# A change to a kernel

A Trainium2 kernel in Tile. Each change is traced through the code before it is run; then its result is given, and at the end why.

## The inputs

From the reference program:

~~~python
D_MODEL = 1024
BATCH = 1
SEQ = 256
DEPTH = 2
N_META = 16
HEAD_DIM = 64
N_Q_HEADS = 8
N_KV_HEADS = 2
GROUP = N_Q_HEADS // N_KV_HEADS
ATTN_WIDTH = N_Q_HEADS * HEAD_DIM
KV_WIDTH = N_KV_HEADS * HEAD_DIM
WINDOW = 128
BLOCK = 128
CONV_CH = D_MODEL // 2
CONV_WIDTH = 31
N_BUCKETS = 32
MAX_DISTANCE = 128
D_FF = 2816
N_EXPERTS = 8
TOP_K = 2
D_EXPERT = 1408
N_DENSE = (DEPTH + 1) // 2
N_MOE = DEPTH // 2
ALPHA = (2 * DEPTH) ** 0.25
BETA = (8 * DEPTH) ** -0.25
LN_EPS = 1e-5
Q_END = ATTN_WIDTH
K_END = Q_END + KV_WIDTH
V_END = K_END + KV_WIDTH
GLU_END = V_END + 2 * CONV_CH
GA_END = GLU_END + D_MODEL
GC_END = GA_END + D_MODEL
IN_WIDTH = GC_END
GRID_W = 64
CTX_LEN = 256
N_MIXERS = 2
N_HEADS = 16
HEAD_DIM_2 = D_MODEL // N_HEADS
NA_KH = 8
NA_KW = 16
NA_QCB = NA_KW
NA_KCB = 2 * NA_KW
WA_KV_HEADS = 4
WA_GROUPS = N_HEADS // WA_KV_HEADS
WA_WINDOW = 128
WA_BLOCK = 128
FFN_RES = 0.5
ROPE_BASE = 10000.0
N_MOD = 9
ALPHA_2 = (2 * DEPTH) ** 0.25
NEG_INF = -1e30
def setup_inputs(seed=0):
    out = dict(first_inputs(seed))
    for name, value in second_inputs(seed + 1).items():
        if name != "x":
            out[name + "_2"] = value
    return out
def setup_inputs(seed=0):
    import zlib
    import numpy as np
    out = dict(_drawn_inputs(seed))
    spreads = {}
    factors = {'conv_b': 4.659,
     'conv_ln_g': 14.112,
     'conv_ln_b': 26.286,
     'sinks': 23.664,
     'ctx_2': 121.39,
     'b_mod_2': 7.934,
     'na_rpb_2': 64.0,
     'wa_sinks_2': 143.894,
     'rel_bias': 2.817,
     'c_ctx_2': 3.21}
    for name, (base, spread) in spreads.items():
        noise = np.random.default_rng([zlib.crc32(name.encode()), seed]).standard_normal(out[name].shape)
        drawn = base * np.exp(spread * noise) if base else spread * noise
        out[name] = __import__('jax').numpy.asarray(drawn.astype(out[name].dtype))
    for name, factor in factors.items():
        out[name] = (out[name] * factor).astype(out[name].dtype)
    return out
~~~

## The kernel

This version passes the check below. Parts that the changes do not touch are left out, as marked.

~~~python
import functools
import itertools
import math
from contextlib import ExitStack, contextmanager, nullcontext
import numpy as np
import concourse.bass as bass
import concourse.tile as tile
from concourse import mybir
from concourse._compat import with_exitstack
from concourse.masks import make_identity
F32 = mybir.dt.float32
F32R = mybir.dt.float32r
# ... lines 13 to 15 left out
OP = mybir.AluOpType
PSUM = bass.MemoryType.PSUM
AX = mybir.AxisListType.X
P = 128
D = 1024
KD = D // P
SEQ = 256
N_META = 16
L = N_META + SEQ
CTX = 256
W2 = SEQ + CTX
LAT, CT = N_META, L
# ... lines 28 to 45 left out
PAR = [("emb_ln_g", D), ("emb_ln_b", D), ("ln1_g", 2 * D), ("ln1_b", 2 * D), ("ln2_g", 2 * D), ("ln2_b", 2 * D),
       ("conv_b", 2 * CONV_CH), ("conv_ln_g", 2 * CONV_CH), ("conv_ln_b", 2 * CONV_CH), ("c_2", D), ("c_ctx_2", D),
       ("ln_g_2", 6 * D), ("ln_b_2", 6 * D)]
# ... lines 49 to 110 left out
class Net:
    def __init__(self, ctx, tc, a):
        self.tc, self.nc, self.a = tc, tc.nc, a
        self.cp = ctx.enter_context(tc.tile_pool(name="const", bufs=1))
        self.raws = ctx.enter_context(tc.tile_pool(name="raws", bufs=1))
# ... lines 116 to 118 left out
    xtb = 3
# ... lines 120 to 123 left out
    def pool(self, name, **kw):
        return self.tc.tile_pool(name=name, bufs=1, reuse_waits="tile", **kw)
    @contextmanager
    def weights(self, parts):
        with ExitStack() as es:
            if parts > 2:
                wx = es.enter_context(self.pool("wx"))
                self.turns = itertools.cycle([(self.wp, 2), (wx, parts - 2)] + [(self.wp, 2)] * (parts == 3))
            else:
                self.turns = itertools.cycle([(self.wp, 2)])
            yield
    def unit(self, src, kc, ncol):
        nc = self.nc
        raw = self.raws.tile([P, kc, ncol], F32, name="raw", tag="raw", bufs=4)
        nc.sync.dma_start(out=raw, in_=src)
        wp, bufs = next(self.turns)
        w = wp.tile([P, 2, kc, ncol], F32R, name="wt", tag="wt", bufs=bufs)
        nc.scalar.activation(w[:, 0], raw, AF.Copy)
        nc.vector.tensor_sub(w[:, 1], raw, w[:, 0])
        return w[:, 0], w[:, 1]
    def wslice(self, w, k0, kc, c0, n):
        return w[k0 * P:(k0 + kc) * P, c0:c0 + n].rearrange("(k p) n -> p k n", p=P)
    def mm_ps(self):
        return self.pm.tile([P, 512], F32, name="mm", tag="mm", bufs=self.nmm)
    def tr_ps(self):
        return self.ps.tile([P, 512], F32, name="tr", tag="tr", bufs=2)
    def x_ps(self, tag, bufs=1):
        return self.px.tile([P, 512], F32, name=tag, tag=tag, bufs=bufs)
    def back_ps(self):
        return self.x_ps(*next(self.backs)) if self.backs else self.tr_ps()
# ... lines 154 to 160 left out
    def main_banks(self, n):
        self.nmm = n
        with self.pool(f"mm{n}", space=PSUM) as self.pm:
            yield
    @contextmanager
    def banks(self, name):
        with self.pool(name, space=PSUM) as self.px:
            yield
# ... lines 169 to 174 left out
        pt = self.mm_ps()
# ... lines 176 to 180 left out
    def linear(self, w, col0, ncols, u, c0, n, evac, kc=KD, step=256):
        for c in range(0, ncols, step):
            nn = min(step, ncols - c)
            wt = self.unit(self.wslice(w, 0, kc, col0 + c, nn), kc, nn)
            for m in range(nn // P):
                evac(c // P + m, self.prod(wt, m, u, c0, n, kc))
            self.fill()
    def split(self, src, hi, lo, scale=1.0):
        nc = self.nc
        nc.scalar.activation(hi, src, AF.Copy, scale=scale)
        if scale == 1.0:
            nc.vector.tensor_sub(lo, src, hi)
        else:
            nc.vector.scalar_tensor_tensor(lo, src, scale, hi, op0=OP.mult, op1=OP.subtract)
    def stats(self, src, n, f):
        st = self.ln.tile([P, 2, 6], F32, name="st", tag="st", bufs=4)
# ... lines 197 to 199 left out
    def moments(self, st, n, f):
        nc = self.nc
        mv = self.ln.tile([P, 3], F32, name="mv", tag="mv", bufs=4)
        nc.vector.bn_aggr(out=mv[:n, 0:2], in_=st[:n, :f // 512].rearrange("p a b -> p (a b)"))
        nc.vector.tensor_scalar(mv[:n, 1:2], mv[:n, 1:2], EPS, None, op0=OP.add)
        nc.gpsimd.tensor_tensor(mv[:n, 2:3], mv[:n, 1:2], self.mhalf[:n], op=OP.pow)
        return mv
    def center(self, xt, mv, n, f):
        nc = self.nc
        nc.vector.tensor_scalar(xt[:n, :f], xt[:n, :f], mv[:n, 0:1], mv[:n, 2:3],
                                op0=OP.subtract, op1=OP.mult)
    def to_tokens(self, r, cols, n, kc):
        nc = self.nc
        xt = self.ln.tile([P, kc * P], F32, name="xt", tag="xt", bufs=self.xtb)
        pts = []
        for h in range(kc // 4):
            pt = self.tr_ps()
            for k in range(4):
                nc.tensor.transpose(pt[:n, k * P:(k + 1) * P], r[:, 4 * h + k, cols:cols + n], self.ident)
            nc.scalar.activation(xt[:n, h * 512:(h + 1) * 512], pt[:n], AF.Copy)
            pts.append(pt)
        st = self.stats(lambda i: pts[i][:n], n, kc * P)
        self.center(xt, self.moments(st, n, kc * P), n, kc * P)
        return xt
    def to_features(self, xs, toks, kc, evac, later=None):
# ... lines 225 to 227 left out
        for k in range(kc):
# ... lines 229 to 231 left out
            for (t0, n), xt in zip(toks, xs):
                self.nc.tensor.transpose(pt[:, o + t0 - b0:o + t0 - b0 + n], xt[:n, k * P:(k + 1) * P],
# ... lines 234 to 245 left out
    def affine_out(self, g, b, ga, ba, u, ra, c0, n):
        nc = self.nc
        sl = slice(c0, c0 + n)
        def evac(k, pt):
            t = self.ln.tile([P, 272], F32, name="ut", tag="ut", bufs=2)[:, :n]
# ... lines 251 to 253 left out
        def later(k, pt):
            if k % 3 == 2:
                nc.vector.tensor_scalar(ra[:, k, sl], pt, ga[:, k:k + 1], ba[:, k:k + 1], op0=OP.mult, op1=OP.add)
# ... lines 257 to 259 left out
    def consts(self):
        self.ident = self.cp.tile([P, P], F32, name="ident")
        make_identity(self.nc, self.ident)
        self.mhalf = self.cp.tile([P, 1], F32, name="mhalf")
        self.nc.vector.memset(self.mhalf, -0.5)
    def params(self):
        nc, cp, a = self.nc, self.cp, self.a
# ... lines 267 to 270 left out
        self.cols = cp.tile([P, n], F32, name="cols")
        self.colsA = cp.tile([P, n], F32, name="colsA")
        nc.sync.dma_start(out=self.cols, in_=a["par"])
        self.sk1 = cp.tile([P, 2, NH1], F32, name="sk1")
        nc.scalar.dma_start(out=self.sk1.rearrange("p a b -> p (a b)"),
                            in_=bass.AP(tensor=a["sinks"].tensor, offset=a["sinks"].offset, ap=[[0, P], [1, 16]]))
        self.sk2 = cp.tile([P, NH2], F32, name="sk2")
        nc.scalar.dma_start(out=self.sk2,
                            in_=bass.AP(tensor=a["wa_sinks_2"].tensor, offset=a["wa_sinks_2"].offset, ap=[[0, P], [1, 16]]))
    def scaled_params(self, pool):
        nc, a = self.nc, self.a
        hc = self.cp.tile([P, 2, 2, KC], F32, name="hc")
        self.half = hc
        for i in range(2):
            for j, nm in enumerate(("conv_ln_g", "conv_ln_b")):
                nc.vector.tensor_scalar(hc[:, i, j], self.col(nm, 4 * i, 4), 0.5, None, op0=OP.mult)
        self.dw = pool.tile([P, 2, KC, CONV_W], F32, name="dw")
        dw = self.dw.rearrange("p i k j -> p (i k j)")
        nc.sync.dma_start(out=dw, in_=a["taps"])
        nc.vector.tensor_scalar(dw, dw, 0.5, None, op0=OP.mult)
    def col(self, name, i=0, n=KD, scaled=False):
        c = self.at[name] + i
        return (self.colsA if scaled else self.cols)[:, c:c + n]
    def silu_c(self):
        nc, cp, tc = self.nc, self.cp, self.tc
        s = cp.tile([P, KD, 32], F32, name="csilu")
        nc.vector.memset(s, 0.0)
        for t, nm in enumerate(("c_2", "c_ctx_2")):
            th = cp.tile([P, KD], F32, name=f"ct{t}")
            nc.scalar.activation(th, self.col(nm), AF.Tanh, scale=0.5)
            nc.vector.scalar_tensor_tensor(th, th, 1.0, self.col(nm), op0=OP.add, op1=OP.mult)
# ... lines 302 to 307 stand in the diff
        QW = 1536
        for qd in range(NMOD * D // QW):
            pt = self.wm_ps()
            for k in range(KD):
                raw = pool.tile([P, QW], F32, name="wm", tag="wm", bufs=self.nwm)
                nc.sync.dma_start(out=raw, in_=a["w_mod_2"][i, k * P:(k + 1) * P, qd * QW:(qd + 1) * QW])
                for j in range(4):
                    nc.tensor.matmul(pt[32 * j:32 * j + 32, :384], s[:, k, :], raw[:, j * 384:(j + 1) * 384],
                                     start=k == 0, stop=k == KD - 1, tile_position=(0, 32 * j))
                if k < KD - 1:
                    yield
            ev = pool.tile([P, 384], F32, name="wme", tag="wme", bufs=2)
            nc.scalar.activation(ev, pt[:, :384], AF.Copy)
            for t in range(2):
# ... lines 322 to 327 stand in the diff
        rows = pool.tile([P, D], F32, name="mrow", tag="xt", bufs=self.xtb)
        rows = rows[:72, :3 * P].rearrange("r (t c) -> r t c", c=P)
        nc.gpsimd.dma_start(out=rows[:, 0:2], in_=md[i].rearrange("t (r c) -> r t c", c=P))
        nc.gpsimd.dma_start(out=rows[:, 2], in_=a["b_mod_2"][i].rearrange("(r c) -> r c", c=P))
        pt = self.tr_ps()
        for t in range(2):
            nc.vector.tensor_add(rows[:, t], rows[:, t], rows[:, 2])
            nc.tensor.transpose(pt[:, t * P:t * P + 72], rows[:, t], self.ident[:72, :72])
        for t in range(2):
            nc.vector.tensor_copy(self.mod[:, i, t], pt[:, t * P:t * P + 72])
    mods = None
    def fill(self, n=1):
        for _ in range(n):
            if self.mods is not None and next(self.mods, self) is self:
                self.mods = None
    def mcol(self, i, t, j):
        return self.mod[:, i, t, j * KD:(j + 1) * KD]
    def modulated(self, i, t, js, g, b, nm):
        nc = self.nc
        G = self.cp.tile([P, KD], F32, name=f"G{nm}")
        B = self.cp.tile([P, KD], F32, name=f"B{nm}")
        sh, sc = self.mcol(i, t, js), self.mcol(i, t, js + 1)
        if g is None:
            nc.vector.tensor_scalar(G, sc, 1.0, None, op0=OP.add)
            return G, sh
        nc.vector.scalar_tensor_tensor(G, sc, 1.0, g, op0=OP.add, op1=OP.mult)
        nc.vector.scalar_tensor_tensor(B, sc, 1.0, b, op0=OP.add, op1=OP.mult)
        nc.vector.tensor_add(B, B, sh)
        return G, B
    def bias1_in(self, bp):
        nc, a = self.nc, self.a
        self.bias_in = []
        for nm, src, shape in (("oh", "onehot", [N_BUCKETS, WB]), ("rb", "rel_bias", [N_BUCKETS, NH1]),
                               ("mask1", "mask1", [P, 432])):
            t = bp.tile(shape, F32, name=nm)
            nc.scalar.dma_start(out=t, in_=a[src])
            self.bias_in.append(t)
    def bias1(self, pool, bp):
        nc, a, tc = self.nc, self.a, self.tc
        oh, rb, mask = self.bias_in
        B = pool.tile([P, NH1, 432], F32, name="bias1")
        pt = self.tr_ps()
# ... lines 370 to 383 left out
    def embed(self):
# ... lines 385 to 387 left out
        for i, (t0, n) in enumerate(TOK1):
            xt = self.ln.tile([P, D], F32, name="xt", tag="xt", bufs=self.xtb)
            nc.sync.dma_start(out=xt[:n], in_=a["meta_tokens"] if i == 0 else x[:, i - 1])
            xs.append(xt)
# ... lines 392 to 394 left out
        for (t0, n), xt in zip(TOK1, xs):
            mv = self.moments(self.stats(lambda i: xt[:n, i * 512:(i + 1) * 512], n, D), n, D)
            todo.append((xt, mv, n, D))
            if len(todo) > 1:
                self.center(*todo.pop(0))
        nc.vector.tensor_scalar(self.colsA, self.cols, ALPHA, None, op0=OP.mult)
        self.center(*todo.pop(0))
        return xs
    def attention1(self, i, pool, q, kT, vtok, B, o):
        nc = self.nc
        tiles = [(0, 16, 16, 0), (16, 128, 144, 16), (144, 128, 272, 160)]
        for q0, n, nk, b0 in tiles[i:]:
            for g in range(NKV1):
                S, m, rs = [], pool.tile([P, 4], F32, name="m1", tag="m1", bufs=2), \
                    pool.tile([P, 8], F32, name="rs1", tag="rs1", bufs=2)
                for hh in range(4):
# ... lines 411 to 414 left out
                    nc.tensor.matmul(sp[:n, :nk], q[po:po + HD, h // 2, q0:q0 + n], kT[po:po + HD, var, :nk],
                                     start=True, stop=True)
                    sb = pool.tile([P, L], F32, name="sb", tag="sb", bufs=6)
                    nc.vector.tensor_tensor_reduce(out=sb[:n, :nk], in0=sp[:n, :nk], in1=B[:n, h, b0:b0 + nk],
                                                   scale=1.0, scalar=self.sk1[:n, i, h:h + 1], op0=OP.add,
# ... lines 420 to 423 left out
                nc.vector.tensor_scalar(m[:n], m[:n], -1.0, None, op0=OP.mult)
# ... lines 425 to 430 left out
                pm = self.tr_ps()
                nch = (nk - 16) // P
                pts = []
                for hh in range(4):
                    nc.vector.tensor_scalar(S[hh][:n, :nk], S[hh][:n, :nk], rs[:n, 4 + hh:5 + hh], None, op0=OP.mult)
# ... lines 436 to 438 left out
                if nch:
                    for hh in range(4):
                        pb = self.tr_ps()
# ... lines 442 to 445 left out
                        nc.scalar.activation(PTb[:, :nch].rearrange("p a b -> p (a b)"), pb[:, :nch * P], AF.Copy)
                        pts.append(PTb)
                for hp in range(2):
# ... lines 449 to 457 left out
                    self.split(po_[:, :n], o[0][:, 2 * g + hp, q0:q0 + n], o[1][:, 2 * g + hp, q0:q0 + n])
                self.fill()
    def mixer1(self, i, pool, hA, u, B):
# ... lines 461 to 464 left out
        q, acc = hA[:, 0:4, CT:CT + L], hA[:, 4:8, CT:CT + L]
# ... lines 466 to 468 left out
        def kv_evac(m, pt):
            if m == 0:
                nc.scalar.activation(kT[:, 0], pt, AF.Copy)
                nc.vector.tensor_copy(kT[0:HD, 1], pt[HD:P])
                nc.vector.tensor_copy(kT[HD:P, 1], pt[0:HD])
            else:
                nc.scalar.activation(vT, pt, AF.Copy)
                tp = self.tr_ps()
# ... lines 477 to 482 left out
        for c in range(2):
            def val_evac(m, pt):
                nc.scalar.activation(hp[:, 2 * c + m, PAD:], pt, AF.Copy)
            def gate_evac(m, pt):
# ... lines 487 to 489 left out
                nc.vector.scalar_tensor_tensor(h, th, 1.0, h, op0=OP.add, op1=OP.mult)
# ... lines 491 to 493 left out
        def q_evac(m, pt):
            nc.scalar.activation(q[:, m, c0:c0 + n], pt, AF.Copy, scale=HD ** -0.5)
# ... lines 496 to 499 left out
        for s in range(2):
            def g_evac(m, pt):
                nc.scalar.activation(gt[s][:, m, c0:c0 + n], pt, AF.Tanh, scale=0.5)
            self.linear(w, 1792 + s * D, D, u, c0, n, g_evac)
        for k in range(KC):
            ac = acc[:, k, c0:c0 + n]
            nc.vector.tensor_scalar(ac, hp[:, k, c0:c0 + n], self.dw[:, i, k, 0:1], self.col("conv_b", 4 * i + k, 1),
                                    op0=OP.mult, op1=OP.add)
            for j in range(1, CONV_W):
                nc.vector.scalar_tensor_tensor(ac, hp[:, k, c0 + j:c0 + j + n], self.dw[:, i, k, j:j + 1], ac,
                                               op0=OP.mult, op1=OP.add)
        cT = [self.V[0][:, 4 * s:4 * s + 4, CT:CT + L] for s in range(2)]
        def conv_evac(k, pt):
# ... lines 513 to 515 left out
            nc.vector.tensor_scalar(y, pt, self.col("conv_ln_g", 4 * i + k, 1), self.col("conv_ln_b", 4 * i + k, 1),
                                    op0=OP.mult, op1=OP.add)
            nc.vector.scalar_tensor_tensor(y, th, 1.0, y, op0=OP.add, op1=OP.mult)
            self.split(y, cT[0][:, k, c0:c0 + n], cT[1][:, k, c0:c0 + n], scale=0.5)
        self.norm(acc, c0, toks, conv_evac, kc=KC)
        mix = self.V
        def pa_evac(m, pt):
            g = gt[0][:, m, c0:c0 + n]
            nc.vector.scalar_tensor_tensor(g, g, 1.0, pt, op0=OP.add, op1=OP.mult)
        def pc_evac(m, pt):
            ga, g = gt[0][:, m, c0:c0 + n], gt[1][:, m, c0:c0 + n]
            nc.vector.scalar_tensor_tensor(g, g, 1.0, pt, op0=OP.add, op1=OP.mult)
            nc.vector.tensor_add(g, g, ga)
            self.split(g, mix[0][:, m, c0:c0 + n], mix[1][:, m, c0:c0 + n], scale=0.5)
        self.linear(a["w_attn_proj"][i], 0, D, o, c0, n, pa_evac, kc=4, step=512)
        self.linear(a["w_conv_proj"][i], 0, D, cT, c0, n, pc_evac, kc=4, step=512)
# ... lines 532 to 534 left out
        self.linear(a["w_out"][i], 0, D, mix, c0, n, r_evac)
    def swiglu(self, pool, wa, ca, wv, cv, wd, u, c0, n, out_evac, parts=PARTS, scale_by=None, hbufs=10):
        nc = self.nc
        for pi, (f0, fn) in enumerate(parts):
            hid = []
            for c in range(0, fn, 2):
                m2 = min(2, fn - c)
                ua = self.unit(self.wslice(wa, 0, KD, ca + (f0 + c) * P, m2 * P), KD, m2 * P)
                uv = self.unit(self.wslice(wv, 0, KD, cv + (f0 + c) * P, m2 * P), KD, m2 * P)
# ... lines 544 to 555 left out
                self.fill(1 + (c == 2))
            for c in range(0, D, 256):
                wt = self.unit(self.wslice(wd, f0, fn, c, 256), fn, 256)
# ... lines 559 to 564 left out
                self.fill()
# ... lines 566 to 570 left out
    def route(self, pool, rp, h32):
# ... lines 572 to 589 left out
        pt = self.mm_ps()
# ... lines 591 to 594 left out
        pt = self.mm_ps()
# ... lines 596 to 606 left out
        pt = self.tr_ps()
# ... lines 608 to 610 left out
        pc = self.tr_ps()
# ... lines 612 to 614 left out
        nc.vector.tensor_scalar(pos[:, :, :NE], msk, -1.0e4, 1.0e4, op0=OP.mult, op1=OP.add)
# ... lines 616 to 618 left out
        nc.vector.tensor_scalar(g[:, :, 2:3], g[:, :, 1:2], 1.0, None, op0=OP.add)
        nc.vector.reciprocal(g[:, :, 2:3], g[:, :, 2:3])
        nc.vector.tensor_mul(g[:, :, 3:4], g[:, :, 1:2], g[:, :, 2:3])
        for t in range(2):
            for s in range(2):
                nc.vector.tensor_scalar(tw[:, t, s], tw[:, t, s], g[:, t, 2 + s:3 + s], None, op0=OP.mult)
# ... lines 625 to 633 left out
        nc.vector.tensor_reduce(rank, big, axis=AX, op=OP.add)
        for j in range(3):
            nc.vector.scalar_tensor_tensor(sel[:, j], rank, float(j), ov, op0=OP.is_equal, op1=OP.mult)
        for x in (pos, wgt):
# ... lines 638 to 640 left out
            nc.vector.tensor_reduce(x[:, :, NE:], pr, axis=AX, op=OP.add)
# ... lines 642 to 644 left out
        nc.vector.tensor_reduce(ix, sel, axis=AX, op=OP.add)
# ... lines 646 to 648 left out
    def moe(self, pool, xs, h32, hA):
        nc = self.nc
        rows = []
        for j, nm in enumerate(("ln1_g", "ln1_b")):
            ap = self.a[nm]
            rows.append(pool.tile([P, D], F32, name=f"r{nm}", tag=f"y{j}", bufs=2))
            nc.gpsimd.dma_start(out=rows[j], in_=bass.AP(tensor=ap.tensor, offset=ap.offset + D, ap=[[0, P], [1, D]]))
        with self.pool("route") as rp:
            pos, wgt, over = self.route(pool, rp, h32)
        xh = pool.tile([P, 2, D], F32R, name="xh")
        xl = pool.tile([P, 2, D], F32R, name="xl")
        for t in range(2):
            nc.vector.tensor_mul(xs[t], xs[t], rows[0])
            nc.vector.tensor_add(xs[t], xs[t], rows[1])
            self.split(xs[t], xh[:, t], xl[:, t])
        self.identr = pool.tile([P, P], F32R, name="identr")
        nc.vector.tensor_copy(self.identr, self.ident)
        args = (pool, pos, wgt, xh, xl)
        es = [nc.values_load(over[0:1, j:j + 1], engines=[mybir.EngineType.SP], min_val=0, max_val=NE - 1)
              for j in range(3)]
        n = nc.values_load(over[0:1, 3:4], min_val=0, max_val=3)
        runs = [[(e, 0), (e + 1, 0)] for e in range(0, NE, 2)] + [[(NE, P), (NE + 1, P)]]
        cur, late = self.dispatch(*args, runs[0]), None
        for j in range(NE // 2):
            ys = [self.expert(pool, 2 * j, cur, 0, late)]
            nxt = self.dispatch(*args, runs[j + 1]) if j < 3 else None
            ys.append(self.expert(pool, 2 * j + 1, cur, 1, None))
            late = functools.partial(self.combine, hA, ys, cur)
# ... lines 677 to 682 stand in the diff
        late()
        with self.tc.If(n > 1):
            ys = [self.expert(pool, es[j], cur, j, None) for j in range(2)]
            self.combine(hA, ys, cur)
        with self.tc.If(n == 1):
            self.combine(hA, [self.expert(pool, es[0], cur, 0, None)], cur)
        with self.tc.If(n > 2):
            cur = self.dispatch(*args, [(NE + 2, P)])
            self.combine(hA, [self.expert(pool, es[2], cur, 0, None)], cur)
    def dispatch(self, pool, pos, wgt, xh, xl, todo):
        nc = self.nc
        perm = pool.tile([P, 2, 2, P], F32R, name="perm", tag="perm", bufs=2)
        permT = pool.tile([P, 2, SEQ], F32R, name="permT", tag="permT", bufs=2)
        ws = pool.tile([P, 2], F32, name="ws", tag="ws", bufs=2)
        for i in range(2):
            e, s0 = todo[min(i, len(todo) - 1)]
            for t in range(2):
                nc.vector.tensor_scalar(perm[:, t, i], self.slots[:, s0 // P], pos[:, t, e:e + 1], None,
                                        op0=OP.is_equal)
        c0 = CT if todo[0][0] in (0, 4) else LAT
        u = [x[:, :, c0:c0 + 2 * P] for x in self.V]
        for k in range(0, KD, 2):
            for i, x in enumerate((xh, xl)):
                pt = self.x_ps("ga", 2)
                for j in range(2):
# ... lines 708 to 713 left out
                else:
                    nc.scalar.activation(dst, src, AF.Copy)
# ... lines 716 to 721 left out
        for i in range(len(todo)):
# ... lines 723 to 725 left out
            nc.scalar.activation(permT[:, i], pt.bitcast(F32), AF.Copy)
        return u, permT, ws
    def expert(self, pool, e, cur, s, late):
# ... lines 729 to 732 left out
        for c in range(0, D_EXP, 512):
# ... lines 734 to 742 left out
            pt = self.tr_ps()
# ... lines 744 to 747 left out
        y = [pool.tile([P, D], F32R, name=f"y{i}", tag=f"y{i}", bufs=2) for i in range(2)]
        for c in range(0, D, 512):
            pt = self.x_ps("pg", 1) if c else self.x_ps("pu", 1)
            self.by_slots(a["moe_w_down"], e, hT[0], hT[1], D_EXP // P, c, 512, pt)
            nc.scalar.activation(y[0][:, c:c + 512], pt, AF.Copy, scale=ws[:, s:s + 1])
            nc.vector.scalar_tensor_tensor(y[1][:, c:c + 512], pt, ws[:, s:s + 1], y[0][:, c:c + 512],
                                           op0=OP.mult, op1=OP.subtract)
# ... lines 755 to 766 left out
    def by_slots(self, w, e, uh, ul, kc, c, cn, pt):
        nc = self.nc
        for k0 in range(0, kc, 4):
            kn = min(4, kc - k0)
            src = w[0, bass.ds(e, 1), k0 * P:(k0 + kn) * P, c:c + cn].rearrange("e (k p) n -> p (e k) n", p=P)
            hi, lo = self.unit(src, kn, cn)
            for k in range(kn):
                first, last = k0 + k == 0, k0 + k == kc - 1
                nc.tensor.matmul(pt[:, :cn], uh[:, k0 + k], hi[:, k], start=first, stop=False)
                nc.tensor.matmul(pt[:, :cn], ul[:, k0 + k], hi[:, k], start=False, stop=False)
                nc.tensor.matmul(pt[:, :cn], uh[:, k0 + k], lo[:, k], start=False, stop=last)
    def ffn2(self, i, j, hA, n, after, order=(0, 1)):
# ... lines 779 to 782 left out
        for t in range(len(gs)):
            g = self.cp.tile([P, KD], F32, name=f"fg{i}{j}{t}")
            nc.vector.tensor_scalar(g, self.mcol(i, t, 2 + 6 * j), FFN_RES, None, op0=OP.mult)
            gates.append(g)
        def evac(m, pt, g):
            for t, (c0, cn) in enumerate(gs):
                if g[0] <= c0 < g[0] + g[1]:
                    r = hA[:, m, c0:c0 + cn]
                    nc.vector.scalar_tensor_tensor(r, pt[:, c0 - g[0]:c0 - g[0] + cn], gates[t][:, m:m + 1], r,
                                                   op0=OP.mult, op1=OP.add)
        def up(hid, ua, uv, g):
            sl = slice(g[0], g[0] + g[1])
            for m in range(2):
                pa = self.prod(ua, m, self.U, *g, KD)
                pv = self.prod(uv, m, self.U, *g, KD)
                t = pool.tile([P, n], F32, name="sl", tag="sl", bufs=2)[:, :g[1]]
                nc.scalar.activation(t, pa, AF.Silu)
                nc.vector.tensor_mul(t, t, pv)
                self.split(t, hid[m][0][:, sl], hid[m][1][:, sl])
        def down(hid, wt, c, g):
            for m in range(wt[0].shape[-1] // P):
                pt = self.mm_ps()[:, :g[1]]
                for k, (hh, hl) in enumerate(hid):
                    self.mm3(pt, wt[0][:, k, m * P:(m + 1) * P], wt[1][:, k, m * P:(m + 1) * P],
                             hh[:, g[0]:g[0] + g[1]], hl[:, g[0]:g[0] + g[1]], k == 0, k == len(hid) - 1)
                evac(c // P + m, pt, g)
        with self.pool("ffn") as pool:
            for pi, (f0, fn) in enumerate(PARTS2):
                hid = [[pool.tile([P, n], F32R, name=nm, tag=nm, bufs=8) for nm in ("hh", "hl")] for _ in range(fn)]
                todo = []
                for c in range(0, fn, 2):
                    ua = self.unit(self.wslice(w, 0, KD, (f0 + c) * P, 256), KD, 256)
                    uv = self.unit(self.wslice(w, 0, KD, D_FF + (f0 + c) * P, 256), KD, 256)
                    todo.append((c, ua, uv))
                    if pi == c == 0 and len(gs) == 2:
                        continue
                    for g in ([gs[x] for x in order] if len(todo) == 2 else [(0, n)]):
# ... lines 820 to 830 stand in the diff
                        after(gi)
    def ln2(self, i, j, hA, nxt):
        g, b = self.col("ln_g_2", (3 * i + j) * KD), self.col("ln_b_2", (3 * i + j) * KD)
        ga, ba = (self.col(nm, (3 * i + j) * KD, scaled=True) for nm in ("ln_g_2", "ln_b_2"))
        def f(t):
            G, B = self.modulated(nxt[0], t, nxt[1], g, b, f"{i}{j}{t}")
            c0 = t * SEQ
            self.norm(hA, c0, TOK2, self.affine_out(G, B, ga, ba, self.U, hA, c0, SEQ))
        return f
    def stack_q(self, dst, src, scale=1.0):
        nc = self.nc
        nc.scalar.activation(dst[0:HD], src, AF.Copy, scale=scale)
        nc.vector.scalar_tensor_tensor(dst[HD:P], src, scale, dst[0:HD], op0=OP.mult, op1=OP.subtract)
    def stack_k(self, kh, kl, src):
        nc = self.nc
        nc.scalar.activation(kh[0:HD], src, AF.Copy)
        nc.scalar.activation(kh[HD:P], src, AF.Copy)
        nc.vector.tensor_sub(kl[0:HD], src, kh[0:HD])
        nc.vector.tensor_copy(kl[HD:P], kl[0:HD].bitcast(F32))
    def scores(self, pool, it):
        nc = self.nc
        q, kh, kl, bias, init = it["q"], it["kh"], it["kl"], it["bias"], it["init"]
        nk = kh.shape[-1]
        sp = self.s_ps()
        nc.tensor.matmul(sp[:, :nk], q, kh, start=True, stop=False)
# ... lines 856 to 861 left out
        else:
# ... lines 863 to 865 left out
            nc.vector.tensor_tensor_reduce(out=sp[:, :nb], in0=sp[:, :nb], in1=bias, scale=1.0, scalar=init,
                                           op0=OP.add, op1=OP.min, accum_out=m)
# ... lines 868 to 873 left out
        self.norm_eng.tensor_scalar(Pt[:, :nk], Pt[:, :nk], rs, None, op0=OP.mult)
        return Pt
    def turn(self, it, Pt, i):
        nc = self.nc
        nch = it["kh"].shape[-1] // P
        tp = self.tr_ps()
# ... lines 880 to 885 left out
        else:
            nc.scalar.activation(dst, src, AF.Copy)
# ... lines 888 to 892 left out
    def attend(self, pool, items, fill):
        n = len(items)
        Pt = {}
        for i in range(n + 5):
# ... lines 897 to 912 left out
            if i < n - 1:
                fill(i)
    def mixer_out(self, i, w_o, hA, n, after):
        nc = self.nc
        def evac(m, pt, g):
            for t, (c0, cn) in enumerate(halves(n)):
                if g[0] <= c0 < g[0] + g[1]:
                    r = hA[:, m, c0:c0 + cn]
                    nc.vector.scalar_tensor_tensor(r, pt[:, c0 - g[0]:c0 - g[0] + cn], self.mcol(i, t, 5)[:, m:m + 1], r,
                                                   op0=OP.mult, op1=OP.add)
        wts = [(c, self.unit(self.wslice(w_o, 0, KD, c, 256), KD, 256)) for c in range(0, D, 256)]
# ... lines 924 to 940 left out
    def interleave(self, gens, length):
# ... lines 942 to 946 left out
        def fill(j, rest):
            if j < len(gens):
                n = -(-left[j] // rest)
                left[j] -= n
                for _ in itertools.islice(gens[j], n):
                    pass
        return need, fill
    def units(self, srcs):
        ahead = None
        for src, kc, ncol in srcs:
            w, ahead = ahead, self.unit(src, kc, ncol)
            if w is not None:
                yield w
        yield ahead
    def prod_steps(self, w, m, u, c0, n, evac):
        pt = self.mm_ps()[:, :n]
        for k in range(KD):
# ... lines 964 to 967 left out
            yield
    def token_steps(self, wt, u, t, out):
        nc = self.nc
        pt = self.mm_ps()[:, :256]
        for k in range(KD):
# ... lines 973 to 976 left out
            if k == KD - 1:
                nc.scalar.activation(out, pt, AF.Copy)
            if k % 2:
                yield
    def na(self, i):
# ... lines 982 to 984 left out
        with self.pool("na") as pool, self.tc.manual_schedule(engines={mybir.EngineType.PE}):
# ... lines 986 to 988 left out
            wu = self.units([(self.wslice(w, 0, KD, s * D + g4 * 256, 256), KD, 256)
                             for g4 in range(4) for s in range(3)])
            st = {}
            def products(g4):
# ... lines 993 to 998 left out
                for c0, cn in gs:
                    for m in range(2):
# ... lines 1001 to 1004 left out
                        yield from self.prod_steps(wq, m, self.U, c0, cn, q_evac)
                wk = next(wu)
                for c0, cn in gs:
                    for m in range(2):
# ... lines 1009 to 1013 left out
                        yield from self.prod_steps(wk, m, self.U, c0, cn, k_evac)
                wv = next(wu)
                for t in range(4):
                    yield from self.token_steps(wv, self.U, t, vt[:, t])
            need, fill = self.interleave([products(g4) for g4 in range(4)], 48)
# ... lines 1019 to 1029 left out
            def pair(p):
# ... lines 1031 to 1052 left out
                def done():
                    po = mine[-1]["po"]
                    if p < 6:
                        nc.scalar.activation(o32[:, p], po, AF.Copy)
# ... lines 1057 to 1066 left out
            self.attend(pool, items, lambda i: fill(i // 16 + 1, 16 - i % 16))
            for hq in range(6):
                self.split(o32[:, hq], self.U[0][:, hq], self.U[1][:, hq])
    def wa(self, i):
# ... lines 1071 to 1073 left out
        with self.pool("wa") as pool, self.tc.manual_schedule(engines={mybir.EngineType.PE}):
# ... lines 1075 to 1081 left out
            nc.vector.tensor_scalar(nsk, self.sk2, -1.0, None, op0=OP.mult)
# ... lines 1083 to 1085 left out
            def roped(pt, scale, put):
                x = pool.tile([P, SEQ], F32, name="rx", tag="rx", bufs=3)
                nc.scalar.activation(x, pt, AF.Copy, scale=scale)
                yield
                yield
                rp = self.tr_ps()
# ... lines 1092 to 1097 left out
            wu = self.units([(self.wslice(w, 0, KD, c, 256), KD, 256) for c in (DQ, DQ + DKV, 0, 256, 512, 768)])
            qs = {}
            def beside(steps, others):
                for _ in steps:
                    next(others, None)
                    yield
                for _ in others:
                    yield
            def products():
                wk = next(wu)
                side = iter(())
                for c0, cn in halves(W2):
                    for m in range(2):
# ... lines 1111 to 1115 left out
                        yield from beside(self.prod_steps(wk, m, self.U, c0, cn, put if c0 else got.append), side)
                        side = iter(()) if c0 else roped(got[0], 1.0, put)
                wv = next(wu)
                for t in range(4):
                    yield from self.token_steps(wv, self.U, t, vt[:, t])
            def queries(g4):
# ... lines 1122 to 1124 left out
                for m in range(2):
# ... lines 1126 to 1131 left out
                    yield from beside(self.prod_steps(wq, m, self.U, 0, SEQ, got.append), side)
                    side = roped(got[0], -HD ** -0.5, put)
                yield from side
            need, fill = self.interleave([products()] + [queries(g4) for g4 in range(4)], 18)
            items = []
            def pair(p):
# ... lines 1138 to 1149 left out
                def done():
                    po = mine[-1]["po"][:, :SEQ]
                    if p < 6:
                        nc.scalar.activation(o32[:, p], po, AF.Copy)
# ... lines 1154 to 1163 left out
            self.attend(pool, items, lambda i: fill(i // 8 + 2, 8 - i % 8))
            for hq in range(6):
                self.split(o32[:, hq], self.U[0][:, hq, 0:SEQ], self.U[1][:, hq, 0:SEQ])
    def final(self, hA, out):
        nc, a = self.nc, self.a
        off = (3 * 1 + 2) * D
        gb = []
        for nm in ("ln_g_2", "ln_b_2"):
            t = self.ln.tile([P, D], F32, name=f"row_{nm}")
            nc.scalar.dma_start(out=t, in_=bass.AP(tensor=a[nm].tensor, offset=a[nm].offset + off, ap=[[0, P], [1, D]]))
            gb.append(t)
        todo = []
        for t0, n in TOK2:
            pts = []
            for h in range(2):
                pt = self.back_ps() if t0 else self.tr_ps()
                for k in range(4):
                    nc.tensor.transpose(pt[:, k * P:(k + 1) * P], hA[:, 4 * h + k, t0:t0 + n], self.ident)
                pts.append(pt)
            todo.append((t0, pts, self.moments(self.stats(lambda i: pts[i], n, D), n, D)))
        for t0, pts, mv in todo:
            xt = self.ln.tile([P, D], F32, name="xt", tag="xt", bufs=self.xtb)
            for h in range(2):
                sl = slice(512 * h, 512 * h + 512)
                nc.vector.scalar_tensor_tensor(xt[:, sl], pts[h], mv[:, 0:1], gb[0][:, sl], op0=OP.subtract, op1=OP.mult)
                nc.vector.scalar_tensor_tensor(xt[:, sl], xt[:, sl], mv[:, 2:3], gb[1][:, sl], op0=OP.mult, op1=OP.add)
                nc.sync.dma_start(out=out[0, t0:t0 + P, sl], in_=xt[:, sl])
    def run(self, out):
        a = self.a
        self.consts()
        with ExitStack() as es:
            hA = self.block1(es)
            h2 = hA[:, :, LAT:LAT + W2]
            self.xtb = 3
            self.U = [x[:, :, LAT:LAT + W2] for x in self.V]
            with self.ffn_phase(4):
# ... lines 1200 to 1211 stand in the diff
                self.wa(1)
            with self.ffn_phase(4):
                self.mixer_out(1, a["wa_w_o_2"][0], h2, SEQ, self.ln2(1, 1, h2, (1, 6)))
                self.ffn2(1, 1, h2, SEQ, lambda t: None)
                self.final(h2, out)
    @contextmanager
    def ffn_phase(self, parts):
        with self.weights(parts), self.main_banks(3), self.banks("pf"), self.pool("ln2", side="right") as self.ln:
            self.lag, self.backs = 4, itertools.repeat(("tb", 3))
            yield
            self.lag, self.backs = 0, None
    def block1(self, es):
        nc, a = self.nc, self.a
        self.act = es.enter_context(self.pool("act", side="right"))
        hA = self.act.tile([P, KD, WID], F32, name="hA")
        u = self.V = [self.act.tile([P, KD, WID], F32R, name=f"u{s}") for s in range(2)]
        with ExitStack() as e1:
            e1.enter_context(self.main_banks(2))
            with ExitStack() as e2:
                e2.enter_context(self.banks("px1"))
                self.backs, self.lag = itertools.cycle([("sc", 2), ("sc", 2), ("pv", 1)]), 1
                bpool = e2.enter_context(self.pool("bias", side="right"))
                mp = e2.enter_context(self.pool("modw", side="right"))
                with self.weights(2):
                    with self.pool("ln") as self.ln:
                        with self.pool("bprep", side="right") as bp, self.tc.manual_schedule(engines=FIRST):
                            self.bias1_in(bp)
                            xs = self.embed()
                            self.to_features(xs, TOK1, KD, *self.affine_out(*self.ln_cols("emb_ln", 0), u, hA, 0, L))
# ... lines 1241 to 1249 stand in the diff
                    self.fill(4)
                    with self.pool("ffn1") as pool:
                        self.swiglu(pool, a["ffn_w_gate"][0], 0, a["ffn_w_up"][0], 0, a["ffn_w_down"][0],
                                    u, 0, L, self.add_evac(hA, 0, L))
# ... lines 1254 to 1260 stand in the diff
                self.fill(96)
            self.backs = itertools.cycle([("pg", 1), ("pu", 1), ("ga", 2), ("ga", 2)])
            g, b, ga, ba = self.ln_cols("ln1", 1)
            with self.weights(3), self.pool("moe") as pool, self.banks("pm"):
                h32 = hA[:, :, CT:CT + SEQ]
                def h_evac(k, pt):
                    nc.vector.tensor_scalar(h32[:, k], pt, g[:, k:k + 1], b[:, k:k + 1],
                                            op0=OP.mult, op1=OP.add)
                    nc.scalar.activation(hA[:, k, LAT:CT], pt, AF.Identity, scale=ga[:, k:k + 1],
                                         bias=ba[:, k:k + 1])
                self.xtb = 2
                with self.pool("ln", side="right") as self.ln:
                    xs = self.norm(hA, LAT, TOK2, h_evac)
                    self.backs, self.lag = None, 0
                    self.moe(pool, xs, h32, hA)
        return hA
    def enter_ctx(self, hA):
        nc = self.nc
        ctxp = self.a["ctx_2"].rearrange("b (t p) d -> p (b t) d", p=P)
        xs = []
        for t in range(2):
            xt = self.ln.tile([P, D], F32, name="xc", tag="xt", bufs=self.xtb)
            nc.sync.dma_start(out=xt, in_=ctxp[:, t])
            xs.append(xt)
        G, B = self.modulated(0, 1, 0, None, None, "in1")
        ev = self.affine_out(G, B, None, None, self.V, None, CT, CTX)
# ... lines 1287 to 1293 stand in the diff
def kernel_body(ctx: ExitStack, tc: tile.TileContext, a, out):
    Net(ctx, tc, a).run(out)
_INS = ["x", "meta_tokens", "rel_bias", "w_in",
        "sinks", "w_attn_proj", "w_conv_proj", "w_out", "ln1_g", "ln1_b", "ffn_w_gate", "ffn_w_up", "ffn_w_down",
        "router", "moe_w_gate", "moe_w_up", "moe_w_down", "ctx_2", "w_mod_2",
        "b_mod_2", "ln_g_2", "ln_b_2", "ffn_w_in_2", "ffn_w_out_2", "na_w_qkv_2", "na_w_o_2", "na_rpb_2",
        "wa_w_qkv_2", "wa_w_o_2", "wa_sinks_2"]
def kernel(**inputs):
    import concourse.bacc as _bacc
    from concourse.bass_utils import run_bass_kernel_spmd as _run
    nc = _bacc.Bacc("TRN2", target_bir_lowering=False, num_devices=1)
    arrays, args = {}, {}
    for name in _INS:
        arr = np.ascontiguousarray(inputs[name])
        arrays[f"in_{name}_dram"] = arr
        args[name] = nc.dram_tensor(f"in_{name}_dram", arr.shape, mybir.dt.from_np(arr.dtype),
                                    kind="ExternalInput").ap()
    laid = {"par": np.concatenate([np.reshape(inputs[n], (-1, P)) for n, _ in PAR]).T,
            "taps": np.reshape(inputs["conv_dw"], (2, CONV_W, KC, P)).transpose(3, 0, 2, 1).reshape(P, -1)}
    for name, arr in laid.items():
        arrays[f"in_{name}_dram"] = arr = np.ascontiguousarray(arr)
        args[name] = nc.dram_tensor(f"in_{name}_dram", arr.shape, mybir.dt.from_np(arr.dtype),
                                    kind="ExternalInput").ap()
    for name, arr in shape_constants().items():
        arrays[f"const_{name}_dram"] = arr
        args[name] = nc.dram_tensor(f"const_{name}_dram", arr.shape, mybir.dt.from_np(arr.dtype),
                                    kind="ExternalInput").ap()
    out = nc.dram_tensor("out_0_dram", (1, SEQ, D), F32, kind="ExternalOutput").ap()
# ... lines 1322 to 1325 left out
~~~

## The check

Each version is built for the chip and then run in the instruction-level simulator with its race detector on. The run must end, and the outputs must be finite and agree with the reference within bounds. A version can fail by a data race, a semaphore race, a deadlock, NaN or inf, wrong values, a read of memory that it has not written, or a refusal by the build. The simulator fills memory that was never written with NaN and refuses most reads of bytes that still belong to an earlier tile. Tile gives a tile its slot at its first write; tiles of one tag take their slots in the order in which the code first writes them, while other ready work may be reordered; a deadlock over slots is found when the kernel is built. The race detector takes semaphore waits and drains, with what follows from them, as order. Queue order serves between TensorE's matmuls and transposes, except in the row-tile case below; on another engine it does not order a compute instruction's write after an earlier compute instruction's read, whatever the distance. It also counts as data races, when nothing orders them, two engines on one PSUM bank and 32-partition quadrant, reads included; two matmuls from different row tiles of one tiling mode into one bank and quadrant; and two Pool instructions in which different Q7 cores both read or both write the same 16 partitions, the cores being counted from each operand's start partition. A wait on an engine's compute instruction covers its earlier compute instructions. Most reads of SBUF or PSUM bytes last written under another tensor's name are refused, padding included.

## Change 1, to the kernel above

~~~diff
--- before.py
+++ after.py
@@ -302,6 +302,10 @@
             nc.vector.tensor_scalar(s[:, :, t], th, 0.5, None, op0=OP.mult)
         self.mod = cp.tile([P, 2, 2, NMOD * KD], F32, name="mod")
         self.csilu = s
+        self.unit2 = cp.tile([P, 2, 32], F32, name="unit2")
+        nc.vector.memset(self.unit2, 0.0)
+        for t in range(2):
+            nc.vector.memset(self.unit2[:, t, t:t + 1], 1.0)
         self.md = tc.dram_tile([2, 2, NMOD * D], F32, name="md")
     def modulation(self, pool, i):
         nc, a, md, s = self.nc, self.a, self.md, self.csilu
@@ -322,6 +326,33 @@
                 with self.tc.issue_after(self.bias_read.ins) if qd + 6 * i < 4 else nullcontext():
                     nc.gpsimd.dma_start(out=md[i, t, qd * QW:(qd + 1) * QW].rearrange("(j n) -> j n", j=4),
                                         in_=ev[t:P:32])
+            yield
+    def modulation_by_rows(self, i, q0, q1):
+        nc, a, md = self.nc, self.a, self.md
+        QW = 512
+        for qd in range(q0, q1):
+            acc = self.ln.tile([P, D], F32, name="macc", tag="xt", bufs=self.xtb).rearrange("p (t n) -> p t n", t=2)
+            for k0 in range(0, KD, 4):
+                raw = self.raws.tile([P, 4, QW], F32, name="raw", tag="raw", bufs=4)
+                nc.sync.dma_start(out=raw, in_=self.wslice(a["w_mod_2"][i], 4 * (k0 // 4), 4, qd * QW, QW))
+                for k in range(4):
+                    for t in range(2):
+                        c = self.csilu[:, k0 + k, t:t + 1]
+                        if k0 + k == 0:
+                            nc.vector.tensor_scalar(acc[:, t], raw[:, k], c, None, op0=OP.mult)
+                        else:
+                            nc.vector.scalar_tensor_tensor(acc[:, t], raw[:, k], c, acc[:, t], op0=OP.mult, op1=OP.add)
+                if k0 == 0:
+                    yield
+            pt = self.tr_ps()
+            for t in range(2):
+                for j in range(4):
+                    nc.tensor.matmul(pt[32 * j:32 * j + 32, :P], self.unit2[:, t], acc[:, t, j * P:(j + 1) * P],
+                                     start=t == 0, stop=t == 1, tile_position=(0, 32 * j))
+            ev = self.ln.tile([P, 272], F32, name="mev", tag="ut", bufs=2)[:, :P]
+            nc.scalar.activation(ev, pt[:, :P], AF.Copy)
+            for t in range(2):
+                nc.gpsimd.dma_start(out=md[i, t, qd * QW:(qd + 1) * QW].rearrange("(j n) -> j n", j=4), in_=ev[t:P:32])
             yield
     def mod_cols(self, pool, i):
         nc, a, md = self.nc, self.a, self.md
@@ -677,6 +708,7 @@
             cur = nxt
             if j == 1:
                 self.na_bias(pool)
+                self.mod_cols(self.ln, 0)
             if j == 2:
                 self.enter_ctx(hA)
         cur = self.dispatch(*args, runs[-1])
@@ -820,11 +852,15 @@
                         for c_, ua, uv in todo:
                             up(hid[c_:c_ + 2], ua, uv, g)
                     todo = []
+                    self.fill()
                 if pi < len(PARTS2) - 1 or len(gs) == 1:
                     for c in range(0, D, 256):
                         down(hid, self.unit(self.wslice(wd, f0, fn, c, 256), fn, 256), c, (0, n))
+                        self.fill()
                 else:
                     wts = [(c, self.unit(self.wslice(wd, f0, fn, c, 256), fn, 256)) for c in range(0, D, 256)]
+                    if i == 0 and j == 1:
+                        self.mod_cols(self.ln, 1)
                     for gi, g in enumerate(gs):
                         for c, wt in wts:
                             down(hid, wt, c, g)
@@ -1200,12 +1236,14 @@
                 g, b, ga, ba = self.ln_cols("ln2", 1)
                 G, B = self.modulated(0, 0, 0, g, b, "in0")
                 self.norm(h2, 0, TOK2, self.affine_out(G, B, ga, ba, self.U, h2, 0, SEQ))
+                self.mods = self.modulation_by_rows(1, 0, 9)
                 self.ffn2(0, 0, h2, W2, self.ln2(0, 0, h2, (0, 3)), order=(1, 0))
             self.nsc, self.npv, self.norm_eng = 3, 1, self.nc.vector
             with self.weights(2), self.main_banks(2), self.banks("pn"):
                 self.na(0)
             with self.ffn_phase(4):
                 self.mixer_out(0, a["na_w_o_2"][0], h2, W2, self.ln2(0, 1, h2, (0, 6)))
+                self.mods = self.modulation_by_rows(1, 9, 18)
                 self.ffn2(0, 1, h2, W2, self.ln2(0, 2, h2, (1, 0)))
                 self.ffn2(1, 0, h2, W2, self.ln2(1, 0, h2, (1, 3)))
             with self.weights(2), self.main_banks(2), self.banks("pw"):
@@ -1241,9 +1279,9 @@
                             self.scaled_params(bpool)
                             self.silu_c()
                             B = self.bias1(bpool, bp)
-                        self.mods = itertools.chain(self.modulation(mp, 0), self.modulation(mp, 1))
                     with self.pool("mix1") as pool, self.pool("lnc") as self.ln:
                         self.mixer1(0, pool, hA, u, B)
+                self.mods = self.modulation(mp, 0)
                 with self.weights(3):
                     with self.pool("ln") as self.ln:
                         self.norm(hA, 0, TOK1, self.affine_out(*self.ln_cols("ln1", 0), u, hA, 0, L))
@@ -1254,7 +1292,6 @@
                 with self.weights(2):
                     with self.pool("ln") as self.ln:
                         self.norm(hA, 0, TOK1, self.affine_out(*self.ln_cols("ln2", 0), u, hA, 0, L))
-                        self.mod_cols(self.ln, 0)
                     self.fill(4)
                     with self.pool("mix1") as pool, self.pool("lnc") as self.ln:
                         self.mixer1(1, pool, hA, u, B)
@@ -1287,7 +1324,6 @@
         def later(k, pt):
             nc.scalar.activation(hA[:, k, CT:CT + CTX], pt, AF.Copy, scale=ALPHA)
         self.to_features(xs, TOK2, KD, ev, later)
-        self.mod_cols(self.ln, 1)
     def ln_cols(self, nm, i):
         return [self.col(f"{nm}_{x}", i * KD, scaled=sc) for sc in (False, True) for x in ("g", "b")]
 @with_exitstack
~~~

### Trace

1. Hunks in diff order.
 - `silu_c`: adds `unit2` [128, 2, 32] F32 in the const pool, 256 B per partition, with three memsets.
 - `modulation_by_rows`: a new generator. It uses `xt` (`macc`), `raw`, one `tr` bank, `ut` (`mev`), and writes DRAM `md[i]`.
 - `moe`: `mod_cols(self.ln, 0)` at `j == 1`, touching `xt`, `tr` and `mod[:, 0]`.
 - `ffn2`: `self.fill()` in two places, and `mod_cols(self.ln, 1)` in the last part of `ffn2(0, 1)`.
 - `run`: two assignments of `self.mods`, rows 0..8 and 9..17.
 - `block1`: `mods` becomes `modulation(mp, 0)` alone and starts after `mixer1(0)`; `mod_cols(0)` leaves the `ln2` norm.
 - `enter_ctx`: `mod_cols(1)` is removed.

2. `unit2`. `memset(self.unit2, 0.0)` writes all 64 columns, then `unit2[:, t, t:t+1]` gets 1.0, at flat columns 0 and 33. All writers are VectorE through a tracked tile. The slice `unit2[:, t]` is [128, 32], contiguous. As the stationary operand it sums 128 partitions into output row t and puts zero in the other 31 rows. The 256 B is small and no total can be formed with the shapes left out.

3. Shapes and indices of the generator. `QW = 512`, and qd runs 0..17 over both calls, so 18 * 512 = 9216 = 9 * 1024 columns.
 - For k0 = 0 and 4, `4 * (k0 // 4)` is 0 and 4, so `wslice` reads rows 0..511 and 512..1023, giving [128, 4, 512].
 - The `raw` tile is 4 * 512 * 4 = 8192 B, the size of the existing [128, 8, 256] tiles, so that tag does not grow.
 - `macc` is [128, 1024], viewed as [128, 2, 512].
 - k0 + k = 0 writes `acc[:, t]` whole through `tensor_scalar`; the seven later k add onto it. No element is read before that first write.
 - The scalar is `csilu[:, k, t:t+1]`, a [128, 1] fp32 pointer operand, a legal form by the Trainium skill's VectorE page. All SBUF inputs start at partition 0, so no inputs start in different quadrants.

4. The matmuls. For t = 0, j = 0..3 each write `pt[32j:32j+32, :128]` with start; t = 1 adds with stop. Does t = 1's group, or the start of j = 1, clear j = 0's partial? The Trainium skill's PSUM page says a first matmul clears its bank over the quadrants it writes only. Each j is its own quadrant, so row 32j keeps t = 0's sum and t = 1 adds zero there; row 32j + 1 gets t = 1's sum. All four use row position 0 with K = 128, so these are column tiles of one row tile, on disjoint quadrants. Two row tiles never meet here.

5. Evacuation. `pt[:, :P]` reads 128 rows by 128 columns, all written. `mev` is [128, 272], the same as `ut`, and its first 128 columns are filled. `ev[t:P:32]` takes rows t, 32+t, 64+t, 96+t. The destination splits 512 into (j = 4, n = 128), so j*128 + n matches `acc[:, t, j * P:(j + 1) * P]`. The values are the same dot products as before, in fp32.

6. How many yields per call? Each qd yields after k0 = 0 and once at the end: nine rows give 18 yields. How many fills does `ffn2` make? `PARTS2` is in lines left out. D_FF / 128 = 22, and `hid` has `bufs=8` per tag with all fn tiles of a part live together, so fn <= 8 and at least three parts exist. Each trip handles a pair of columns (`256`), so the trips number 11. The first does `continue` when `len(gs) == 2`, leaving 10 fills. The parts before the last give 4 fills each, 8 for three parts. The total is 18. With four parts it would be 22, also enough.

7. Trips by hand. Fill 1 runs qd = 0, k0 = 0 and stops; fill 2 runs k0 = 4, the matmuls, and both DMAs, then yields. Fill 18 ends qd = 8 with both DMAs issued. In the second call fill 18 ends qd = 17. The last fill falls in the final part's trip over `c`, before `wts` is built and before `mod_cols(self.ln, 1)`. So every piece of `md[1]` is written, in program order, before the read in `mod_cols`. `md` is a `tc.dram_tile`, so the read-after-write is tracked. The generator left at its last yield is replaced, or ends at the next fill in `ffn2(1, 0)`, where `next(self.mods, self) is self` sets None.

8. Can a `macc` held across a yield block the `xt` ring? `xtb` is 3 in `ffn_phase`. Between its two halves only `up`, `down` and `unit` run; neither calls `norm`. `after(gi)` runs in the final part after the even number 18, so no `macc` is half done when the two `xt` tiles of a norm are taken. With four parts the generator is also exhausted. The earlier norms come before `self.mods` is set. `raw` has four slots, and the generator's own `raw` tiles are freed by VectorE reads that depend on `macc` and `csilu` only. No later writer is needed, so no cycle forms. The `tr` bank is freed by one ACT copy.

9. Phase 0 modulation. `modulation(mp, 0)` gives 6 * 8 = 48 yields, now from the first feed-forward on. `mp` and the px1 banks are open up to the end of `e2`, and `self.fill(96)` sits inside it, so all 48 finish before `moe`. `bias_read` belongs to the earlier `bias1` setup, and qd < 4 still names it for i = 0. During `mixer1(0)` `mods` is None, which `fill` handles.

10. `mod_cols(self.ln, 0)` in `moe`. There `xtb` is 2 and `xs` filled both slots. Are they free? The last use shown of `xs[t]` is `self.split(xs[t], xh[:, t], xl[:, t])`, before the expert loop. So `mrow` gets a slot at j = 1, is freed by its transposes and adds, and `enter_ctx` at j = 2 takes two. `modulated(0, 1, 0, ...)` in `enter_ctx` reads `mod[:, 0, 1]`, written one trip earlier. The earlier readers named `mcol(0, ...)` all come later still, in `run`.

11. `mod[:, 1]`. The first read is in `ln2(0, 2, h2, (1, 0))`, called by `after(gi)` in `ffn2(0, 1)`. `mod_cols(self.ln, 1)` stands after `wts` and ahead of the loop over gi, in the else branch taken at the last part since n = 512 gives two halves. Gates of `ffn2(1, 0)` and everything in `wa(1)` follow. `mrow` is again tag `xt`, in the `ln2` pool. `rows[:, 0:2]` and `rows[:, 2]` are written for 72 rows before reading.

12. Pool queue neighbours. The new `nc.gpsimd.dma_start` waits on ACT's copy, and the `pow` in `moments` behind it waits for nothing it blocks, since the ACT copy depends on matmuls already traced. `na` with its manual PE order makes no call to `self.fill` in its printed lines.

13. Weighing. The riskiest access is the read of `md[1]` in `mod_cols`, which needs the 18 fills; step 6's count against 18 yields closes it. The `xt` slot in `moe` closes on the split of `xs`. What remains open is only the space, 256 B more in const, and `PARTS2` unseen. The forecast is a pass.

Verdict before the run: it passes the check (chance of passing: 85 in 100).

### Result

The version passed the check.

## Why change 1 passed

A near version produced NaN or inf:

~~~text
NonfiniteError: md_241 has 9216 nan elements, 50%
~~~

From that version to this one:

~~~diff
--- before.py
+++ after.py
@@ -368,5 +368,4 @@
             nc.vector.tensor_copy(self.mod[:, i, t], pt[:, t * P:t * P + 72])
     mods = None
-    nfill = 0
     def fill(self, n=1):
         for _ in range(n):
@@ -710,4 +709,5 @@
             if j == 1:
                 self.na_bias(pool)
+                self.mod_cols(self.ln, 0)
             if j == 2:
                 self.enter_ctx(hA)
@@ -1293,5 +1293,4 @@
                     with self.pool("ln") as self.ln:
                         self.norm(hA, 0, TOK1, self.affine_out(*self.ln_cols("ln2", 0), u, hA, 0, L))
-                        self.mod_cols(self.ln, 0)
                     self.fill(4)
                     with self.pool("mix1") as pool, self.pool("lnc") as self.ln:
~~~

The easiest break is reading `md[0]` before the generator has written it. Reads are tracked only against writes already traced, so `mod_cols` must be called after the stores; this rule follows from the code's order and the message.

`modulation(mp, 0)` now starts after `mixer1(0)`. It has 6 column groups of 8 yields, 48 in all, and advances only when `fill` is called. The near version called `self.mod_cols(self.ln, 0)` right after the `ln2` norm of `block1`, where only the fills of `self.fill(4)` and the first `swiglu` had run.

`md[0]` holds 2 * 9216 = 18432 elements, and 9216 NaN is the 50% in the message. Each group stores 2 * 1536 = 3072, so likely three of the six had been stored. That corresponds to 24 to 31 resumptions; the exact count is not printed.

In the passing version the call stands in `moe` at `j == 1`, after the 48 yields are exhausted, by `self.fill(96)` at the latest. It also precedes `enter_ctx` at `j == 2`, whose `modulated(0, 1, 0, ...)` is the first printed reader of `mod[:, 0]`.

The kernel before the change kept the early call safely, likely because it set `self.mods` before `mixer1(0)`, whose `linear` calls also fill.

On a chip. No chip run of this version is shown, and a pass in the simulator leaves that open.

The trace in hindsight. Step 9 decided it: 6 * 8 = 48 yields, all drained before `moe`, by `self.fill(96)` at the latest, which is what the near version's early read lacked; step 10 placed `mod_cols` before its reader. Step 13 ranked `md[1]` as the riskiest access, while the near version failed on the same kind of read of, likely, `md[0]`.

Steps 6 and 7 recount correctly: 10 + 8 = 18 fills against 18 yields, with no spare for three parts. They rest on `PARTS2`, which is left out, and on `bufs=8`. The result settles that the fills suffice there, and that the unsummed space fits.

To carry over. When a generator that writes a DRAM buffer is started later, count the resumptions before each reader, and move the reader behind the call that drains it.
